# A change to a kernel

A Trainium2 kernel in raw Bass. Each change is traced through the code before it is run; then its result is given, and at the end why.

## The inputs

From the reference program:

~~~python
D_MODEL = 1024
BATCH = 1
SEQ = 256
DEPTH = 1
N_MEM = 256
EPS = 1e-6
NEG = -1e30
A_HEADS = 16
A_HEAD_DIM = 64
A_WIDTH = A_HEADS * A_HEAD_DIM
MOBA_BLOCK = 256
MOBA_TOPK = 3
MOBA_Q_CHUNK = 32
ROPE_THETA = 10000.0
B_HEADS = 8
B_KEY_DIM = 128
B_VAL_DIM = D_MODEL // B_HEADS
B_KEY_WIDTH = B_HEADS * B_KEY_DIM
B_VAL_WIDTH = B_HEADS * B_VAL_DIM
HGRN_CHUNK = 64
X_HEADS = 4
X_HEAD_DIM = D_MODEL // X_HEADS
FFN_HIDDEN = ((8 * D_MODEL + 3 * 256 - 1) // (3 * 256)) * 256
IN_WIDTHS = (A_WIDTH, A_WIDTH, A_WIDTH, B_KEY_WIDTH, B_KEY_WIDTH, B_VAL_WIDTH, B_VAL_WIDTH, D_MODEL, D_MODEL)
IN_WIDTH = A_WIDTH * 3 + B_KEY_WIDTH * 2 + B_VAL_WIDTH * 2 + D_MODEL * 2
DEPTH_2 = 2
CTX_LEN = 256
GRID_W = 64
N_MIXERS = 2
N_LAYERS_A = (DEPTH_2 + 1) // 2
N_LAYERS_B = DEPTH_2 // 2
BRANCH_WIDTH = D_MODEL
DA_HEAD_DIM = 64
DA_HEADS = BRANCH_WIDTH // (2 * DA_HEAD_DIM)
DA_QK_WIDTH = DA_HEADS * 2 * DA_HEAD_DIM
DA_IN_WIDTH = 2 * DA_QK_WIDTH + 2 * BRANCH_WIDTH
def setup_inputs(seed=0):
    out = dict(first_inputs(seed))
    for name, value in second_inputs(seed + 1).items():
        if name != "x":
            out[name + "_2"] = value
    return out
def setup_inputs(seed=0):
    import zlib
    import numpy as np
    out = dict(_drawn_inputs(seed))
    spreads = {}
    factors = {'norm_mix_g': 5.298,
     'hgrn_lb_logits': 2.695,
     'hgrn_norm_g': 7.691,
     'norm_x_g': 8.0,
     'norm_mem_g': 8.0,
     'norm_ffn_g': 3.948,
     'final_norm_g': 2.808,
     'ada_b_2': 2.678,
     'post_g_2': 2.721,
     'a_subln_g_2': 3.35,
     'b_qk_g_2': 8.0}
    for name, (base, spread) in spreads.items():
        noise = np.random.default_rng([zlib.crc32(name.encode()), seed]).standard_normal(out[name].shape)
        drawn = base * np.exp(spread * noise) if base else spread * noise
        out[name] = __import__('jax').numpy.asarray(drawn.astype(out[name].dtype))
    for name, factor in factors.items():
        out[name] = (out[name] * factor).astype(out[name].dtype)
    return out
~~~

## The kernel

This version passes the check below. Parts that the changes do not touch are left out, as marked.

~~~python
import math
from contextlib import ExitStack
import numpy as np
import concourse.bass as bass
from concourse import mybir
F32 = mybir.dt.float32
F32R = mybir.dt.float32r
I32 = mybir.dt.int32
U32 = mybir.dt.uint32
ALU = mybir.AluOpType
ACT = mybir.ActivationFunctionType
AX_X = mybir.AxisListType.X
P = 128
T = 256
D = 1024
DT = D // P
# ... lines 17 to 43 left out
RAW, HL, LOOK = 7, 4, 3
NLIN = 3
def program(nc, dram, out_dram):
    ctx = ExitStack()
    with ctx:
# ... lines 49 to 58 left out
        w_hi = place("w_hi", [P, HL, DT * P], F32R)
        w_lo = place("w_lo", [P, HL, DT * P], F32R)
# ... lines 61 to 88 left out
        Q, K = slab("Q", 3, [DT, T]), slab("K", 4, [DT, T])
# ... lines 90 to 107 left out
        X2, XC = slab("X2", 0, [DT, T]), slab("XC", 1, [DT, T])
        WH, WL = slab("WH", 12, [2, DT, T], F32R), slab("WL", 3, [2, DT, T], F32R)
# ... lines 110 to 112 left out
        Q2, K2 = slab("Q2", 10, [DT, 2 * T]), slab("K2", 8, [DT, 2 * T])
        V2 = slab("V2", 6, [4, D])
# ... lines 115 to 125 left out
        lin = [psum(f"lin{i}") for i in range(NLIN)]
# ... lines 127 to 133 left out
        w_hi_ready, w_lo_ready = sem("w_hi_ready"), sem("w_lo_ready")
# ... lines 135 to 137 left out
        lin_out = [sem(f"lin_out{i}") for i in range(NLIN)]
# ... lines 139 to 149 left out
        op_hi, op_ready = sem("op_hi"), sem("op_ready")
        u_ready = sem("u_ready")
        res_ready = sem("res_ready")
        half_done = sem("half_done")
# ... lines 154 to 171 left out
        steps = []
        tiles = []
        n_lin = [0]
        n_split = [0]
        n_z = [0]
        rot_uses = []
        stage_last = {}
        lin_of = {}
        pending = []
        defer = [False]
# ... lines 182 to 188 stand in the diff
                while k < kts and part != 1:
                    n = min(DT, kts - k)
                    tile = {"stage": stage, "t": tt, "k": k, "n": n, "kind": kind, "i": len(tiles)}
                    tile["s"] = n_split[0]
                    n_split[0] += 1
                    tiles.append(tile)
                    pieces.append(tile)
                    k += n
            g = n_lin[0]
            n_lin[0] += 1
            stage_last[stage] = g
            slot = len(rot_uses)
            if evac[0] == "silu":
                rot_uses.append(("lin", g + 1))
                n_gate[0] += 1
            elif evac[0] == "zgate":
                n_z[0] += 1
                rot_uses.append(("z", n_z[0]))
            if part == 0:
# ... lines 208 to 214 stand in the diff
                s["sq"] = new_sq(evac[3], 0, None, width // P, 1)
                lin_sq[0] = s["sq"]
            s["later"] = defer[0]
            steps.append(("lin", s))
            lin_of[stage, t] = g
            if defer[0]:
                pending.append(s)
        def together(stage, ts):
            members = [s for kind, s in steps if kind == "lin" and (s["stage"], s["t"]) in [(stage, t) for t in ts]]
            members = members[-len(ts):]
            for s in members:
                s["members"] = members
        def operand(H, L, wide=False, ops=None):
            return {"H": H, "L": L, "wide": wide, "ops": ops}
        def new_norm(n_in, W, bank=None):
            n = n_norm[0]
            n_norm[0] += 1
            return {"n": n, "inv": 1.0 / n_in, "w": W, "bank": bank or sum_bank, "own": bank is not None}
        def new_sq(N, k, src, tts, K):
# ... lines 234 to 237 left out
            return {"N": N, "k": k, "src": src, "tts": tts, "K": K, "m": m}
# ... lines 239 to 244 left out
        def own_sums():
            while own_late:
                steps.append(("sqmm", own_late.pop(0)))
        def sq_step(N, k, src, K=DT, after=None, kind="sq"):
            s = new_sq(N, k, src, N["w"] // P, K)
            s["after"] = after
            s["pos"] = n_split[0]
            if kind == "sq":
                steps.append(("sq", s))
                return
            if k:
                steps.append(("sqmm", N["late"]))
            N["late"] = s
            steps.append(("sqa", s))
        def rt_step(N):
            if "late" in N:
                steps.append(("sqmm", N["late"]))
            steps.append(("rt", {"N": N, "n": N["n"], "tts": N["w"] // P}))
        def bc_step(N):
            N["r"] = n_bc[0]
            n_bc[0] += 1
            steps.append(("bc", {"N": N, "n": N["n"], "r": N["r"], "tts": N["w"] // P, "w": N["w"]}))
        def bc_with(N):
            lin_s = steps[-1][1]
            bc_step(N)
            lin_s["bc"] = steps.pop()[1]
        def gain_step(k, src, gain, H, L, after=None, pos=None):
            n_op[0] += 1
# ... lines 273 to 275 left out
        def shift_step(N, layer, st, src, H, L, pos=None):
            first = n_op[0]
            n_op[0] += DT
            n_hi[0] += DT
            for k in range(0, DT, 2):
                steps.append(("shift", {"N": N, "layer": layer, "st": st, "src": src, "H": H, "L": L, "op0": first,
                                        "hi0": n_hi[0] - DT, "u0": n_u[0], "pos": n_split[0] if pos is None else pos,
                                        "k0": k}))
            n_u[0] += DT
# ... lines 285 to 291 left out
        n_norm, n_sq, n_bc, n_op, n_hi, n_u, n_res, n_gate, n_half = ([0] for _ in range(9))
# ... lines 293 to 311 left out
                    tile = {"stage": "ada", "t": n, "k": 0, "n": DT, "kind": "ada", "i": len(tiles), "a": n}
# ... lines 313 to 317 left out
        def ada_turn(g):
            steps.append(("adaturn", {"g": g}))
# ... lines 320 to 362 left out
        ops = []
# ... lines 364 to 369 left out
        def feat8(stage, op, evac, width=T, kts=DT, fill=None):
# ... lines 371 to 426 left out
        def fill_w():
            gate_pieces()
            for _ in range(3):
                if todo:
                    n, t, ev, feat = todo.pop(0)
# ... lines 432 to 443 left out
        ops = []
# ... lines 445 to 470 left out
        for i in range(2 * ROUNDS):
# ... lines 472 to 480 left out
            if kv:
                n, t, ev, feat = kv.pop(0)
# ... lines 483 to 500 left out
        ops = []
        for pr, N in enumerate(hg_norms):
# ... lines 503 to 516 left out
        def residual(stage, op, kts, gain, H, L, beside=None, ada_each=0):
            N = new_norm(D, T)
            ops = []
# ... lines 520 to 540 left out
        def q_x():
            lin_step("q_x", q_todo.pop(0), DT, True, op3, T, ("R", QX, N3))
# ... lines 543 to 545 left out
        def head_x(h):
# ... lines 547 to 554 left out
            return {"units": [u], "blocks": [(0, 0), (128, 256), (256, 128), (384, 384)], "out": (0, 128), "pv": pv,
                    "copies": [(slice(0, 512), probsT, slice(0, 512))], "first": True, "last": True,
                    "evac": ("split", [(CH[:, 2 * h + dv, :], CL[:, 2 * h + dv, :], slice(dv * 256, dv * 256 + 256))
# ... lines 558 to 563 left out
        N4, op4 = residual("wo_x", operand(CH, CL), DT, "norm_ffn", NH, NL)
        steps.append(("silu_c", {}))
        NP = [new_norm(D, T), new_norm(D, T)]
        for t in range(FT):
            if 2 <= t < 2 + 2 * DT:
                ada_some(1)
            if t == 2 + DT + 1:
                ada_turn(0)
            elif t == 2 + 2 * DT + 1:
                ada_turn(1)
            def gate():
                lin_step("gate", t, DT, True, op4, T, ("silu", None, N4))
            def up():
                lin_step("up", t, DT, True, op4, T, ("up", None, N4))
# ... lines 578 to 582 left out
            if 4 <= t < 4 + DT:
                sq_step(NP[1], t - 4, XC[:, t - 4, :], DT, "ctx", "late")
            elif t == 4 + DT:
                rt_step(NP[1])
        ops_c = []
        ffn_done = n_split[0]
        ctx_pieces = []
        def ctx_norm(t):
            if t == 0:
                bc_step(NP[1])
                at = len(steps)
                shift_step(NP[1], 0, 1, XC, WH, WL, ffn_done)
                ops_c.extend(n_op[0] - DT + k + 1 for k in range(DT))
                ctx_pieces.extend(steps[at:])
                del steps[at:]
            elif ctx_pieces:
# ... lines 599 to 616 stand in the diff
            lin_step(stage, t, DT, True, W2, 2 * T, ("act", dst))
# ... lines 618 to 628 stand in the diff
        assert ada_at[0] == DT * ADA_GROUPS
        combo_da, unit_da = len(combos), len(units)
        def head_da(h):
            made = []
            vh = [V2[:, i, h * 128:h * 128 + 128] for i in range(4)]
            for part in range(3):
                us = []
                for s in range(2):
                    qq = Q2[64 * s:64 * s + 64, h, :]
                    kk_ = K2[64 * s:64 * s + 64, h, :]
                    if part < 2:
                        segs = [(0, 512, None)]
                        mm = [(0, 512, qq[:, part * 128:part * 128 + 128], kk_, True, True)]
# ... lines 642 to 646 left out
                if part < 2:
                    blocks = [(kt * 128, kt * 128) for kt in range(4)]
                    copies = [(slice(0, 512), wideT[h % 2][:, :, part * 128:part * 128 + 128], None)]
# ... lines 650 to 653 left out
                if part == 2:
# ... lines 655 to 657 left out
                made.append({"units": us, "blocks": blocks, "out": (0, 128), "pv": pv, "copies": copies, "head": h,
                             "first": True, "last": True, "evac": ("copy", Q2[:, h, :], 512), "need_v": h // 2 * 2})
# ... lines 660 to 663 left out
        def sub_norm(h):
            N = new_norm(P, 512)
            sub.append(N)
            sq_step(N, 0, Q2[:, h, :], 1, ("heads", heads_before + h + 1), "late")
        def sub_apply(h):
            bc_step(sub[h])
            n_res[0] += 1
            steps.append(("headn", {"N": sub[h], "dst": Q2[:, h, :], "gain": ("subln", 0), "res_n": n_res[0],
                                    "heads": heads_before + h + 1}))
        z_early = []
        def gate_early(t):
            z_early.append(t)
            lin_step("z_2", t, DT, True, W2, 2 * T, ("act", K2))
        def fill_da():
            h, part = divmod(fills[0], 3)
            fills[0] += 1
            if part == 1 and h >= 1:
                sub_norm(h - 1)
            elif part == 2 and h >= 1:
                rt_step(sub[h - 1])
            nxt = h + 1
            if part == 0 and nxt < DA_HEADS:
                rope_2(Q2, nxt)
# ... lines 687 to 701 left out
        def gate_half(st, t):
            half = slice(st * T, (st + 1) * T)
# ... lines 704 to 720 left out
        def out_half(st, t):
            half = slice(st * T, (st + 1) * T)
# ... lines 723 to 727 left out
        def add_y(st, k):
            res = XC if st else X2
# ... lines 730 to 762 left out
        for t, N in enumerate(q_norms):
# ... lines 764 to 794 left out
        for part in range(2):
# ... lines 796 to 821 left out
        def fill_gq():
            t, part = divmod(fills_3[0], 2)
# ... lines 824 to 847 left out
        splits = [t for t in tiles if t["kind"] == "split"]
        assert n_norm[0] <= 40
        done_groups = seen_rt = seen_bc = seen_c = 0
        for kind, s in steps:
# ... lines 852 to 866 left out
        def after_lin(eng, g):
            for b in range(NLIN):
                uses = len(range(b, g + 1, NLIN))
                if uses:
                    eng.wait_ge(lin_out[b], uses)
        def lin_done(eng, s):
            if s["part"] == 0:
                eng.wait_ge(half_done, s["half"])
            else:
                eng.wait_ge(w_used, s["pos"])
        def source_ready(eng, after, first):
# ... lines 878 to 889 left out
            elif after[0] == "heads":
                eng.wait_ge(heads_out, after[1])
        def half_views(i):
            grp, r = divmod(i, ROUNDS)
            half = 1 << (r - 1)
            cutv = lambda a: a.rearrange("p h (b c) -> p (h b) c", c=2 * half)
            hs = slice(4 * grp, 4 * grp + 4)
            return half, cutv(decF[:, :, :]), cutv(decB[:, :, :]), cutv(qb[:, hs, :]), cutv(kh[:, hs, :]), \
# ... lines 898 to 902 left out
        def rot_free(eng, slot):
            if slot >= 2:
                kind, n = rot_uses[slot - 2]
                if kind == "rope":
                    eng.wait_ge(roped, n)
                elif kind == "z":
                    eng.wait_ge(gate_used, n)
                else:
                    eng.wait_ge(lin_out[n % NLIN], n // NLIN + 1)
        block = ctx.enter_context(nc.Block())
        @block.sync
        def _(sp):
# ... lines 915 to 919 left out
            def load(tile):
                i = tile["i"]
                if i >= RAW:
                    old = tiles[i - RAW]
                    if old["kind"] == "split":
                        sp.wait_ge(w_hi_ready, old["s"] + 1)
                        sp.wait_ge(w_lo_ready, old["s"] + 1)
# ... lines 927 to 929 left out
                sp.dma_start(raw[:, i % RAW, 0:n], dram[tile["stage"]][tile["t"], :, tile["k"] * P:tile["k"] * P + n])\
# ... lines 931 to 933 left out
            for k in range(0, DT, 2):
                sp.wait_ge(res_ready, last_res - DT + k + 2)
                sp.dma_start(out_dram[:, k:k + 2, :], X2[:, k:k + 2, :]).then_inc(stored, 16)
            sp.wait_ge(stored, 16 * DT // 2)
        @block.tensor
        def _(pe):
            seen_op = []
            def setup(s):
                pe.wait_ge(tables, 2)
                pe.wait_ge(ms_ready, 1)
                nc.tensor.matmul(sum_bank[:, 0:2], ones[0:64, :], lamt[0:64, 0:2], start=True, stop=True)\
                    .then_inc(tables_pe, 1)
            begun = []
            def linear(s):
# ... lines 948 to 960 stand in the diff
                if g >= NLIN:
                    pe.wait_ge(lin_out[g % NLIN], g // NLIN)
                if s["stage"] in ("br_attn", "wo_x"):
                    pe.wait_ge(heads_out, s["groups"])
                if s["stage"] == "w_out":
                    after_lin(pe, stage_last["br_hgrn"])
                if s["stage"] == "ffn_out":
                    after_lin(pe, stage_last["up"])
                op, W = s["op"], s["w"]
                H, L, wide = op["H"], op["L"], op["wide"]
                new = op["ops"] is not None and op not in seen_op
                if new:
                    seen_op.append(op)
                two_streams = len(H.shape) == 4
                def moving(X, k):
                    return (X[:, :, k, :] if wide else X[:, 0, k, :]) if two_streams else X[:, k, :]
                def tokens(X, k, tt):
                    if two_streams:
                        return X[:, tt // 2, k, tt % 2 * P:(tt % 2 + 1) * P]
                    return X[:, k, tt * P:(tt + 1) * P]
                for tile in s["pieces"]:
                    pe.wait_ge(w_hi_ready, tile["s"] + 1)
                    pe.wait_ge(w_lo_ready, tile["s"] + 1)
                    slot = tile["s"] % HL
                    if not s["feat"]:
                        continue
                    for k in range(tile["n"]) if ks is None else ks:
                        wh = w_hi[:, slot, k * P:(k + 1) * P]
                        wl = w_lo[:, slot, k * P:(k + 1) * P]
                        kk = tile["k"] + k
                        first, final = kk == 0, kk == s["kts"] - 1
                        if new:
                            pe.wait_ge(op_ready, op["ops"][kk])
                        if "gates" in s:
                            pe.wait_ge(gate_used, s["gates"] + kk + 1)
                        nc.tensor.matmul(bank[:, 0:W], wh, moving(H, kk), start=first, stop=False)
                        nc.tensor.matmul(bank[:, 0:W], wh, moving(L, kk), start=False, stop=False)
                        last = nc.tensor.matmul(bank[:, 0:W], wl, moving(H, kk), start=False, stop=final)
                    if ks is None or ks[-1] == DT - 1:
                        last.then_inc(w_used, 1)
                if s["feat"]:
                    return
                slot = s["first_slot"]
# ... lines 1004 to 1010 stand in the diff
                    o = bank[:, tt % 2 * 2 * P:(tt % 2 + 1) * 2 * P]
                    for k in range(DT):
                        wh = w_hi[:, slot:slot + 2, k * P:(k + 1) * P]
                        wl = w_lo[:, slot:slot + 2, k * P:(k + 1) * P]
                        xh, xl = tokens(H, k, tt), tokens(L, k, tt)
                        nc.tensor.matmul(o, xh, wh, start=(k == 0), stop=False)
                        nc.tensor.matmul(o, xh, wl, start=False, stop=False)
                        last = nc.tensor.matmul(o, xl, wh, start=False, stop=(k == DT - 1))
                if s["part"] == 0:
                    last.then_inc(half_done, 1)
                else:
                    last.then_inc(w_used, 2)
            def side_by_side(members):
# ... lines 1024 to 1033 stand in the diff
                def moving(X, k):
                    if len(X.shape) == 4:
                        return X[:, :, k, :] if wide else X[:, 0, k, :]
                    return X[:, k, :]
                for k in range(DT):
                    if op["ops"] is not None:
                        pe.wait_ge(op_ready, op["ops"][k])
                    if "gates" in first:
                        pe.wait_ge(gate_used, first["gates"] + k + 1)
                    for s in members:
                        slot = s["pieces"][0]["s"] % HL
                        bank = lin[s["g"] % NLIN]
                        wh = w_hi[:, slot, k * P:(k + 1) * P]
                        wl = w_lo[:, slot, k * P:(k + 1) * P]
                        nc.tensor.matmul(bank[:, 0:W], wh, moving(H, k), start=k == 0, stop=False)
                        nc.tensor.matmul(bank[:, 0:W], wh, moving(L, k), start=False, stop=False)
                        last = nc.tensor.matmul(bank[:, 0:W], wl, moving(H, k), start=False, stop=k == DT - 1)
                        if k == DT - 1:
                            last.then_inc(w_used, 1)
            def adamm(s):
# ... lines 1054 to 1056 left out
                for half, tile in enumerate(s["pair"]):
                    landed(pe, tile)
                for half, tile in enumerate(s["pair"]):
                    for b in range(2):
                        r0 = 32 * (2 * half + b)
                        last = nc.tensor.matmul(ada_bank[s["g"]][r0:r0 + 32, :], silu_c[:, s["k"], :],
                                                raw[:, tile["i"] % RAW, b * 512:(b + 1) * 512],
                                                start=s["k"] == 0, stop=s["k"] == DT - 1)
                    last.then_inc(ada_used, 1)
            def adaturn(s):
# ... lines 1067 to 1069 left out
                for i in range(4):
                    last = nc.tensor.transpose(o_bank[:, i * P:(i + 1) * P], adaT[:, i * P:(i + 1) * P], ident[:, :])
                last.then_inc(ada_turned, 1)
            def sq(s):
                own, bank = s["N"]["own"], s["N"]["bank"]
                pe.wait_ge(sq2_ready if own else sq_ready, s["m"] + 1)
                c0 = s["N"].get("col", 0)
# ... lines 1077 to 1086 left out
                for tt in range(s["tts"]):
                    src = sqr2[:, s["m"] % 4, tt * P:(tt + 1) * P] if own else sqr[:, s["m"] % 2, tt * P:(tt + 1) * P]
                    last = nc.tensor.matmul(bank[:, c0 + 2 * tt:c0 + 2 * tt + 2], src, ones[:, 0:2], start=(s["k"] == 0 and tt == 0),
                                            stop=(s["k"] == s["K"] - 1 and tt == s["tts"] - 1))
                last.then_inc(sq2_used if own else sq_used, 1)
            def bc(s):
# ... lines 1093 to 1098 left out
                for tt in range(s["tts"]):
                    last = nc.tensor.matmul(s["N"]["bank"][:, tt * P:(tt + 1) * P],
                                            rt[:, s["n"], tt:tt + 1].broadcast_to([P, P]), ident[:, :],
                                            start=True, stop=True)
                last.then_inc(bc_ready, 1)
            def score(u):
# ... lines 1105 to 1121 left out
                for c0, w, q_, k_, st, sp_ in u["mm"]:
                    last = nc.tensor.matmul(u["bank"][:, c0:c0 + w], q_, k_, start=st, stop=sp_)
                last.then_inc(scored, 1)
            def transp(cb):
# ... lines 1126 to 1130 left out
                for c0, d0 in cb["blocks"]:
                    last = nc.tensor.transpose(pt_bank[:, d0:d0 + P], src[:, c0:c0 + P], ident[:, :])
                last.then_inc(transposed, 1)
            def values(cb):
                pe.wait_ge(pt_ready, cb["c"] + 1)
                if "need_v" in cb:
                    after_lin(pe, lin_of["v_2", cb["need_v"]])
                if cb["first"] and cb["g0"]:
                    pe.wait_ge(heads_out, cb["g0"])
                r0, m = cb["out"]
                for c0, w, v_, b, st, sp_ in cb["pv"]:
                    moving = probsT[:, cb["c"] % 2, b[0]:b[0] + b[1]] if isinstance(b, tuple) else b
                    last = nc.tensor.matmul(o_bank[r0:r0 + m, c0:c0 + w], v_, moving, start=st, stop=sp_)
                last.then_inc(pv_done, 1)
            def hform(s):
# ... lines 1146 to 1156 left out
                for h in range(4):
# ... lines 1158 to 1162 left out
                    if r <= LEVELS:
                        for tt in range(2):
                            last = nc.tensor.matmul(b[:, o + tt * P:o + (tt + 1) * P], kv_[:, tt * P:(tt + 1) * P],
                                                    qv[:, tt * P:(tt + 1) * P], start=True, stop=True)
                    else:
                        last = nc.tensor.matmul(b[:, o:o + P], kv_[:, 0:P], qv[:, P:2 * P], start=True, stop=True)
                last.then_inc(hg_scored, 1)
            def hvalues(s):
                grp = s["grp"]
                after_lin(pe, stage_last["g_b"])
                pe.wait_ge(hg_taken, (grp + 1) * (LEVELS + 2))
                for h in range(4):
                    hh = 4 * grp + h
                    b = sc_bank[h // 2]
                    o = (h % 2) * 256
                    v_ = [ib[:, i, hh * P:(hh + 1) * P] for i in range(2)]
                    nc.tensor.matmul(b[:, o:o + P], v_[0], probs[:, h // 2, o:o + P], start=True, stop=True)
                    nc.tensor.matmul(b[:, o + P:o + 2 * P], v_[0], probs[:, 2, h * P:(h + 1) * P], start=True, stop=False)
                    last = nc.tensor.matmul(b[:, o + P:o + 2 * P], v_[1], probs[:, h // 2, o + P:o + 2 * P],
# ... lines 1182 to 1188 stand in the diff
                    do[kind](s)
        @block.gpsimd
        def _(pool):
            nc.gpsimd.memset(mhalf[:, :], -0.5).then_inc(pool_const, 1)
            pool.wait_ge(pool_const, 1)
            for kind, s in steps:
                if kind == "rt":
                    pool.wait_ge(ms_ready, s["i"] + 1)
                    n, w = s["n"], s["tts"]
                    if "many" in s:
# ... lines 1199 to 1205 left out
                if kind == "rope" and s["r"] < roped_a:
                    after_lin(pool, s["after_g"])
                    rot_free(pool, s["slot"])
                    for p0 in range(0, P, 2 * s["half"]):
                        h0, h1 = p0 + s["half"], p0 + 2 * s["half"]
                        ins = nc.gpsimd.tensor_copy(rot[h0:h1, s["slot"] % 2, 0:T], s["dst"][p0:h0, :])
                    ins.then_inc(rot_half, 1)
                if kind == "load_mem":
                    pool.wait_ge(sq_ready, DT)
                    pool.wait_ge(op_ready, DT)
# ... lines 1216 to 1237 left out
                if kind == "hform" and s["r"] >= 2:
# ... lines 1239 to 1241 left out
                    half, _f, Bv, _q, kv_, _qd, kd = half_views(i)
                    w = 2 * half if i < 4 else half
                    nc.gpsimd.tensor_tensor(kd[:, :, 0:w], kv_[:, :, 0:w], Bv[:, :, 0:w], ALU.mult).then_inc(hg_k, 1)
        @block.scalar
        def _(act):
# ... lines 1247 to 1253 left out
            def split(upto, stream):
                for i in range(split_done[0], min(upto, len(splits))):
                    tile = splits[i]
                    if tile["i"] >= stream + RAW - 3:
                        return
                    landed(act, tile)
                    if i >= HL:
                        act.wait_ge(w_used, i - HL + 1)
                    n = tile["n"] * P
                    scal.copy(w_hi[:, i % HL, 0:n], raw[:, tile["i"] % RAW, 0:n]).then_inc(w_hi_ready, 1)
                    split_done[0] = i + 1
            def setup(s):
# ... lines 1266 to 1279 left out
            def silu(s):
                if s["evac"][0] == "silu":
                    after_lin(act, s["g"])
                    r = rot[:, s["slot"] % 2, 0:s["w"]]
                    scal.activation(r, r, ACT.Silu).then_inc(silu_done, 1)
            def square(s, src, W):
                m = s["m"]
                if s["N"]["own"]:
                    if m >= 4:
                        act.wait_ge(sq2_used, m - 3)
                    scal.activation(sqr2[:, m % 4, 0:W], src, ACT.Square).then_inc(sq2_ready, 1)
# ... lines 1291 to 1293 left out
                dst = sqr[:, m % 2, 0:W]
# ... lines 1295 to 1297 left out
            def sq(s):
                source_ready(act, s["after"], s["k"] == 0)
                square(s, s["src"], s["N"]["w"])
            def linear(s):
                g, ev, t, W = s["g"], s["evac"], s["t"], s["w"]
                bank = lin[g % NLIN]
                free = lin_out[g % NLIN]
                if ev[0] == "act":
                    lin_done(act, s)
                    scal.copy(ev[1][:, t, 0:W], bank[:, 0:W]).then_inc(free, 1)
                elif ev[0] == "tok":
# ... lines 1309 to 1315 stand in the diff
                        act.wait_ge(rt_ready, ev[3]["rti"] + 1)
                        for tt in range(2) if s["part"] is None else [s["part"]]:
                            ins = scal.activation(ev[1][:, tt, cs], bank[:, tt * 2 * P:(tt + 1) * 2 * P], ACT.Copy,
                                                  scale=rt[:, n, tt:tt + 1])
                        ins.then_inc(free, 1)
                elif ev[0] == "silu" and not s["later"]:
                    silu(s)
                elif ev[0] == "zgate":
                    lin_done(act, s)
                    rot_free(act, s["slot"])
                    scal.activation(rot[:, s["slot"] % 2, 0:W], bank[:, 0:W], ACT.Silu).then_inc(free, 1)
                elif ev[0] == "qk3":
                    lin_done(act, s)
                    square(s["sq"], bank[:, 0:W], W)
                    scal.activation(ev[1][:, t, 0:W], bank[:, 0:W], ACT.Copy, scale=col(*ev[2])).then_inc(free, 1)
            def zgate(s):
                after_lin(act, s["g"])
                rot_free(act, s["slot"])
                if "heads" in s:
                    scal.activation(rot[:, s["slot"] % 2, 0:s["w"]], s["raw"][:, s["t"], :], ACT.Tanh, scale=0.5).then_inc(silu_2, 1)
                else:
                    scal.activation(rot[:, s["slot"] % 2, 0:s["w"]], s["raw"][:, s["t"], :], ACT.Silu).then_inc(silu_2, 1)
# ... lines 1338 to 1343 left out
            def gain(s):
                act.wait_ge(cols_in, 16)
                source_ready(act, "mem" if s["gain"] == "norm_mem" else s["after"], s["k"] == 0)
                if s["pos"]:
                    act.wait_ge(w_used, s["pos"])
                scal.activation(s["H"], s["src"], ACT.Copy, scale=col(s["gain"], s["k"])).then_inc(op_hi, 1)
            def shift(s):
                if s["pos"]:
                    act.wait_ge(w_used, s["pos"])
                for k in range(s["k0"], s["k0"] + 2):
                    act.wait_ge(u_ready, s["u0"] + k + 1)
                    scal.activation(s["H"][:, s["st"], k, :], probs[:, k % 2, 0:T], ACT.Identity,
                                    bias=ada[:, 24 * s["layer"] + k, s["st"]:s["st"] + 1]).then_inc(op_hi, 1)
            def rope(s):
                if s["after_g"] is not None:
# ... lines 1359 to 1361 left out
                r, hf = s["slot"], s["half"]
# ... lines 1363 to 1368 left out
            def score(u):
# ... lines 1370 to 1373 left out
                for j, (c0, w, mask) in enumerate(u["segs"]):
                    dst = probs[:, i % 4, c0:c0 + w]
                    ins = scal.activation(dst, dst if mask is not None else u["bank"][:, c0:c0 + w], ACT.Exp,
                                          bias=stat[:, 0, i % 4, j:j + 1],
                                          scale=u["scale"] if u["rt"] is None else stat[:, 3, i % 4, 0:1],
                                          accum_out=stat[:, 1, i % 4, j:j + 1])
                ins.then_inc(exped, 1)
            def transp(cb):
# ... lines 1382 to 1384 left out
                for src, dst, cs in cb["copies"]:
                    src = pt_bank[:, src]
                    if cs is not None:
# ... lines 1388 to 1394 left out
                    a = 4 * s["grp"] + 2 * j
                    scal.copy(qb[:, a:a + 2, :], sc_bank[j][:, :].rearrange("p (h t) -> p h t", h=2))\
                        .then_inc(hg_out, 1)
            do = {"setup": setup, "lin": linear, "sq": sq, "sqa": sq, "gain": gain, "shift": shift, "score_exp": score,
                  "transp": transp, "rope": rope, "gates": gates_, "hvalues": hvalues,
                  "silu_c": silu_c_, "adaout": adaout, "zgate": zgate, "evac": silu}
            pos = stream = 0
            for kind, s in steps:
                if kind == "lin":
                    for tile in s["pieces"]:
                        split(pos + LOOK, tile["i"])
# ... lines 1406 to 1412 stand in the diff
                        stream = s["stream"]
                if kind in do:
                    do[kind](s)
        @block.vector
        def _(dve):
            chained = [0]
            split_done = [0]
            vec = nc.vector
            def chain(ins):
                chained[0] += 1
                ins.then_inc(dve_chain, 1)
                dve.wait_ge(dve_chain, chained[0])
            def split(upto, stream):
                for i in range(split_done[0], min(upto, len(splits))):
                    tile = splits[i]
                    if tile["i"] >= stream + RAW - 3:
                        return
                    landed(dve, tile)
                    dve.wait_ge(w_hi_ready, i + 1)
                    if i >= HL:
                        dve.wait_ge(w_used, i - HL + 1)
                    n = tile["n"] * P
                    vec.tensor_sub(w_lo[:, i % HL, 0:n], raw[:, tile["i"] % RAW, 0:n],
                                   w_hi[:, i % HL, 0:n].bitcast(F32)).then_inc(w_lo_ready, 1)
                    split_done[0] = i + 1
            def setup(s):
# ... lines 1439 to 1475 left out
            def linear(s):
                if not s["later"]:
                    evacuate(s)
            def evacuate(s):
                if "bc" in s:
                    bc(s["bc"])
                g, ev, t, W = s["g"], s["evac"], s["t"], s["w"]
                bank = lin[g % NLIN]
# ... lines 1484 to 1487 left out
                if ev[0] == "R":
                    vec.tensor_mul(ev[1][:, t, :], bank[:, 0:W], r_of(ev[2], W)).then_inc(free, 1)
                elif ev[0] == "silu":
                    rot_free(dve, s["slot"])
                    vec.tensor_mul(rot[:, s["slot"] % 2, 0:W], bank[:, 0:W], r_of(ev[2], W)).then_inc(free, 1)
# ... lines 1493 to 1498 left out
                elif ev[0] == "zgate":
                    O_, H, L = ev[1:]
# ... lines 1501 to 1503 left out
                    two_parts(H[:, t, :], L[:, t, :], r).then_inc(gate_used, 1)
                elif ev[0] == "gate_a":
                    dve.wait_ge(gates_ready, ab_gates)
                    vec.scalar_tensor_tensor(ga[:, t, :], ga[:, t, :], 1.0, bank[:, 0:W], ALU.add, ALU.mult).then_inc(free, 1)
# ... lines 1508 to 1513 left out
                elif ev[0] == "add":
                    dve.wait_ge(x_again, 16)
                    vec.tensor_add(ev[1][:, t, :], ev[1][:, t, :], bank[:, 0:W]).then_inc(free, 1)
            def zgate(s):
# ... lines 1518 to 1525 left out
                two_parts(s["H"][:, t, :], s["L"][:, t, :], r).then_inc(gate_used, 1)
# ... lines 1527 to 1537 left out
            def bc(s):
                N = s["N"]
                dve.wait_ge(bc_ready, s["r"] + 1)
                vec.tensor_copy(rstd[:, s["r"] % 2, 0:s["w"]], N["bank"][:, 0:s["w"]]).then_inc(rstd_ready, 1)
# ... lines 1542 to 1547 left out
            def gain(s):
                dve.wait_ge(op_hi, s["hi"])
                vec.scalar_tensor_tensor(s["L"], s["src"], col(s["gain"], s["k"]), s["H"].bitcast(F32), ALU.mult,
                                         ALU.subtract).then_inc(op_ready, 1)
            def shift(s):
                r = r_of(s["N"], T)
                j0, st = 24 * s["layer"], s["st"]
                if s["pos"]:
                    dve.wait_ge(w_used, s["pos"])
                dve.wait_ge(transposed, s["combos"])
                if s["op0"]:
                    dve.wait_ge(op_ready, s["op0"])
                k0 = s["k0"]
# ... lines 1561 to 1564 left out
                for k in range(k0, k0 + (3 if k0 == DT - 2 else 2)):
                    if k < DT:
                        if k >= 2:
                            dve.wait_ge(op_ready, s["op0"] + k - 1)
                        vec.scalar_tensor_tensor(probs[:, k % 2, 0:T], s["src"][:, k, :], coef[:, 0, k:k + 1], r,
                                                 ALU.mult, ALU.mult).then_inc(u_ready, 1)
                    if k:
                        j = k - 1
                        dve.wait_ge(op_hi, s["hi0"] + k)
                        vec.scalar_tensor_tensor(s["L"][:, st, j, :], probs[:, j % 2, 0:T], ada[:, j0 + j, st:st + 1],
                                                 s["H"][:, st, j, :].bitcast(F32), ALU.add, ALU.subtract)\
                            .then_inc(op_ready, 1)
# ... lines 1577 to 1584 left out
            def post(s):
                k, st = s["k"], s["st"]
                r = r_of(s["N"], T)
                if k == 0:
                    after_lin(dve, s["g"])
                    j0 = 24 * s["layer"]
                    if s["res_n"] > 1:
                        dve.wait_ge(res_ready, s["res_n"] - 1)
# ... lines 1593 to 1597 left out
                vec.tensor_add(s["res"][:, k, :], s["res"][:, k, :], u).then_inc(res_ready, 1)
            def final(s):
# ... lines 1600 to 1602 left out
                vec.scalar_tensor_tensor(X2[:, k, :], hres[:, k, :], col("final", k), r_of(s["N"], T), ALU.mult,
                                         ALU.mult).then_inc(res_ready, 1)
            def headn(s):
# ... lines 1606 to 1614 left out
                dve.wait_ge(res_ready, s["res_n"])
# ... lines 1616 to 1623 left out
            def hgate(s):
# ... lines 1625 to 1629 left out
                two_parts(HH[:, two, :], HLo[:, two, :], qb[:, two, :]).then_inc(op_ready, 1)
# ... lines 1631 to 1640 left out
            def score(u):
# ... lines 1642 to 1706 left out
            def hform(s):
# ... lines 1708 to 1722 left out
                half, Fv, Bv, qv, kv_, qd, _kd = half_views(i)
                lo = 0 if i < 4 or r == 1 else half
                vec.scalar_tensor_tensor(qd[:, :, lo:2 * half], qv[:, :, lo:2 * half], sc, Fv[:, :, lo:2 * half],
# ... lines 1726 to 1728 left out
                nb = 4 * T // (2 * half)
                end1 = Fv[:, :, half - 1:half].broadcast_to([P, nb, half])
                end2 = Fv[:, :, 2 * half - 1:2 * half].broadcast_to([P, nb, half])
# ... lines 1732 to 1735 left out
                chain(vec.tensor_mul(Bv[:, :, 0:half], Bv[:, :, 0:half], end2))
                dve.wait_ge(hg_qk, i + 1)
                vec.tensor_mul(Fv[:, :, half:2 * half], Fv[:, :, half:2 * half], end1).then_inc(hg_dec, 1)
# ... lines 1739 to 1756 left out
                ins.then_inc(hg_taken, 1)
            do = {"setup": setup, "lin": linear, "rt": rt_, "bc": bc, "cosr": cosr, "gain": gain, "shift": shift,
                  "post": post, "final": final, "headn": headn, "hgate": hgate, "hpre": hpre, "score_exp": score, "pscale": prob,
                  "values_out": values, "rope": rope, "hprep": hprep, "fmix": fmix, "hform": hform, "htake": htake, "evac": evacuate,
                  "adaturn": adaput, "zgate": zgate}
            pos = stream = 0
            for kind, s in steps:
                if kind == "lin":
                    for tile in s["pieces"]:
                        split(pos + LOOK, tile["i"])
# ... lines 1767 to 1773 stand in the diff
                        stream = s["stream"]
                if kind in do:
                    do[kind](s)
def tiled(w):
    k, n = w.shape
    return np.ascontiguousarray(w.reshape(k // P, P, n // P, P).transpose(2, 1, 0, 3).reshape(n // P, P, k))
def feature_major(x):
    return np.ascontiguousarray(x.T.reshape(DT, P, -1).transpose(1, 0, 2))
def constants():
    p = np.arange(P)
# ... lines 1784 to 1787 left out
    for r in range(1, LEVELS + 1):
        half = 1 << (r - 1)
        s_, t_ = p[:, None], p[None, :]
        masks[:, r - 1] = (s_ // (2 * half) == t_ // (2 * half)) & (s_ // half % 2 == 0) & (t_ // half % 2 == 1)
    inv = np.power(f32(10000.0), -np.arange(0, A_HD, 2, dtype=f32) / f32(A_HD)).astype(f32)
    tab = np.zeros((P, 4, T), f32)
    tok = np.arange(T)
    for j, hd in ((0, DA_HD), (2, GQ_HD)):
        axis = hd // 2
        fr = np.power(f32(10000.0), -np.arange(0, axis, 2, dtype=f32) / f32(axis)).astype(f32)
        ang = np.concatenate([(tok // 64).astype(f32)[:, None] * fr, (tok % 64).astype(f32)[:, None] * fr], -1)
# ... lines 1799 to 1802 left out
def kernel(**inputs):
# ... lines 1804 to 1811 left out
    for name, v in (("norm_mix", a["norm_mix_g"]), ("hgrn", a["hgrn_norm_g"]), ("norm_x", a["norm_x_g"]),
                    ("norm_mem", a["norm_mem_g"]), ("norm_ffn", a["norm_ffn_g"]), ("final", a["final_norm_g"]),
# ... lines 1814 to 1818 left out
    put("invfreq", const.pop("invfreq").reshape(1, P))
# ... lines 1820 to 1852 left out
~~~

## The check

Each version is built for the chip and then run in the instruction-level simulator with its race detector on. The run must end, and the outputs must be finite and agree with the reference within bounds. A version can fail by a data race, a semaphore race, a deadlock, NaN or inf, wrong values, a read of memory that it has not written, or a refusal by the build. The simulator fills memory that was never written with NaN and refuses most reads of bytes that still belong to an earlier tile.

## Change 1, to the kernel above

~~~diff
--- before.py
+++ after.py
@@ -182,7 +182,7 @@
         def evac_pending():
             while pending:
                 steps.append(("evac", pending.pop(0)))
-        def lin_step(stage, t, kts, feat, op, width, evac, kind="split", part=None):
+        def lin_step(stage, t, kts, feat, op, width, evac, kind="split", part=None, which=None):
             pieces = []
             for tt in ([t] if feat else [t, t + 1]):
                 k = 0
@@ -208,7 +208,7 @@
                 n_half[0] += 1
             pos = n_split[0]
             s = {"g": g, "pieces": pieces, "feat": feat, "op": op, "w": width, "evac": evac, "part": part,
-                 "t": t, "stage": stage, "pos": pos, "kind": kind, "kts": kts, "half": n_half[0],
+                 "which": part if which is None else which, "t": t, "stage": stage, "pos": pos, "kind": kind, "kts": kts, "half": n_half[0],
                  "slot": slot, "z": n_z[0], "gate": n_gate[0], "first_slot": None if feat or kind != "split" else (pos - 2) % HL}
             assert feat or (pos % 2 == 0)
             if evac[0] == "qk3":
@@ -599,18 +599,7 @@
                 steps.append(ctx_pieces.pop(0))
         N5, _ = residual("ffn_out", operand(FH, FL), FT, None, None, None, ctx_norm, ada_each=1)
         steps.append(("ahead", {}))
-        rt_step(N5)
-        ada_turn(2)
-        bc_step(N5)
-        for k in range(DT):
-            n_res[0] += 1
-            steps.append(("final", {"N": N5, "k": k, "res_n": n_res[0]}))
-            sq_step(NP[0], k, X2[:, k, :], DT, ("res", n_res[0]))
-        rt_step(NP[0])
-        bc_step(NP[0])
-        shift_step(NP[0], 0, 0, X2, WH, WL)
-        ops2 = [n_op[0] - DT + k + 1 for k in range(DT)]
-        W2 = operand(WH, WL, True, ops2)
+        W2 = operand(WH, WL, True)
         def rope_2(dst, t):
             rope_step(dst[:, t, 0:T], 32, tab2[:, 0, :], tab2[:, 1, :], lin_of["q_2" if dst is Q2 else "k_2", t])
         def wide_2(stage, t, dst):
@@ -618,11 +607,35 @@
         def values_2(t):
             for part in range(2):
                 lin_step("v_2", t, DT, False, W2, 2 * T, ("tok", V2, t, None), "split", part)
-        wide_2("q_2", 0, Q2)
-        wide_2("k_2", 0, K2)
-        steps[-1][1]["members"] = steps[-2][1]["members"] = [steps[-2][1], steps[-1][1]]
+        def held_back(emit):
+            emit()
+            return steps.pop()
+        def context(lin_s, ks, tts=None):
+            steps.append(("context", {"s": lin_s[1], "ks": ks, "tts": tts, "op": max(ops_c)}))
+        q0 = held_back(lambda: wide_2("q_2", 0, Q2))
+        k0 = held_back(lambda: wide_2("k_2", 0, K2))
+        v0 = held_back(lambda: lin_step("v_2", 0, DT, False, W2, 2 * T, ("tok", V2, 0, None), "split", 0, 1))
+        rt_step(N5)
+        ada_turn(2)
+        context(q0, range(DT))
+        bc_step(N5)
+        for k in range(DT):
+            n_res[0] += 1
+            steps.append(("final", {"N": N5, "k": k, "res_n": n_res[0]}))
+            context(k0, [k])
+            sq_step(NP[0], k, X2[:, k, :], DT, ("res", n_res[0]))
+        steps.append(("ahead", {"more": 1}))
+        rt_step(NP[0])
+        context(v0, range(DT), [2])
+        bc_step(NP[0])
+        context(v0, range(DT), [3])
+        shift_step(NP[0], 0, 0, X2, WH, WL)
+        W2["ops"] = [n_op[0] - DT + k + 1 for k in range(DT)]
+        q0[1]["members"] = k0[1]["members"] = [q0[1], k0[1]]
+        q0[1]["context"] = k0[1]["context"] = v0[1]["context"] = True
+        steps += [v0, q0, k0]
         rope_2(Q2, 0)
-        values_2(0)
+        lin_step("v_2", 0, DT, False, W2, 2 * T, ("tok", V2, 0, None), "split", 1, 0)
         rope_2(K2, 0)
         wide_2("q_2", 1, Q2)
         roped_2 = [n_rope[0]]
@@ -948,13 +961,43 @@
                 if "members" in s:
                     if s is s["members"][0]:
                         side_by_side(s["members"])
-                else:
+                elif "context" not in s:
                     products(s, range(DT // 2, DT) if s["g"] in begun else None)
                 if "bc" in s:
                     bc(s["bc"])
             def begin(s):
                 begun.append(s["g"])
                 products(s, range(DT // 2))
+            def context(c):
+                s, H, L = c["s"], c["s"]["op"]["H"], c["s"]["op"]["L"]
+                bank = lin[s["g"] % NLIN]
+                if c["ks"][0] == 0:
+                    pe.wait_ge(lin_out[s["g"] % NLIN], s["g"] // NLIN)
+                    pe.wait_ge(op_ready, c["op"])
+                    for tile in s["pieces"]:
+                        pe.wait_ge(w_hi_ready, tile["s"] + 1)
+                        pe.wait_ge(w_lo_ready, tile["s"] + 1)
+                if s["feat"]:
+                    slot = s["pieces"][0]["s"] % HL
+                    for k in c["ks"]:
+                        wh = w_hi[:, slot, k * P:(k + 1) * P]
+                        wl = w_lo[:, slot, k * P:(k + 1) * P]
+                        nc.tensor.matmul(bank[:, T:2 * T], wh, H[:, 1, k, :], start=k == 0, stop=False)
+                        nc.tensor.matmul(bank[:, T:2 * T], wh, L[:, 1, k, :], start=False, stop=False)
+                        nc.tensor.matmul(bank[:, T:2 * T], wl, H[:, 1, k, :], start=False, stop=k == DT - 1)
+                    return
+                slot = s["first_slot"]
+                for tt in c["tts"]:
+                    o = bank[:, tt % 2 * 2 * P:(tt % 2 + 1) * 2 * P]
+                    for k in c["ks"]:
+                        wh = w_hi[:, slot:slot + 2, k * P:(k + 1) * P]
+                        wl = w_lo[:, slot:slot + 2, k * P:(k + 1) * P]
+                        xh, xl = (X[:, 1, k, tt % 2 * P:(tt % 2 + 1) * P] for X in (H, L))
+                        nc.tensor.matmul(o, xh, wh, start=(k == 0), stop=False)
+                        nc.tensor.matmul(o, xh, wl, start=False, stop=False)
+                        last = nc.tensor.matmul(o, xl, wh, start=False, stop=(k == DT - 1))
+                    if tt == 3:
+                        last.then_inc(half_done, 1)
             def products(s, ks):
                 g = s["g"]
                 bank = lin[g % NLIN]
@@ -1004,7 +1047,7 @@
                 if s["part"] is None:
                     tts = range(2)
                 elif two_streams:
-                    tts = range(2 * s["part"], 2 * s["part"] + 2)
+                    tts = range(2 * s["which"], 2 * s["which"] + 2)
                 else:
                     tts = [s["part"]]
                 for tt in tts:
@@ -1024,10 +1067,12 @@
                 first = members[0]
                 op, W = first["op"], first["w"]
                 H, L, wide = op["H"], op["L"], op["wide"]
+                if "context" in first:
+                    W, wide = T, False
                 if op["ops"] is not None:
                     seen_op.append(op)
                 for s in members:
-                    if s["g"] >= NLIN:
+                    if s["g"] >= NLIN and "context" not in first:
                         pe.wait_ge(lin_out[s["g"] % NLIN], s["g"] // NLIN)
                     pe.wait_ge(w_hi_ready, s["pieces"][0]["s"] + 1)
                     pe.wait_ge(w_lo_ready, s["pieces"][0]["s"] + 1)
@@ -1182,7 +1227,7 @@
                                             start=False, stop=True)
                     if h % 2:
                         last.then_inc(hg_pv, 1)
-            do = {"setup": setup, "lin": linear, "begin": begin, "sq": sq, "sqmm": sq, "bc": bc, "score_mm": score, "transp": transp,
+            do = {"setup": setup, "lin": linear, "begin": begin, "sq": sq, "sqmm": sq, "bc": bc, "score_mm": score, "transp": transp, "context": context,
                   "values": values, "hform": hform, "hvalues": hvalues, "adamm": adamm, "adaturn": adaturn}
             for kind, s in steps:
                 if kind in do:
@@ -1309,7 +1354,7 @@
                     lin_done(act, s)
                     cs = slice(t * P, (t + 2) * P)
                     if ev[3] is None:
-                        a = 0 if s["part"] is None else 2 * s["part"]
+                        a = 0 if s["part"] is None else 2 * s["which"]
                         scal.copy(ev[1][:, a:a + 2, cs], bank[:, :].rearrange("p (t n) -> p t n", t=2)).then_inc(free, 1)
                     else:
                         n = ev[3]["n"]
@@ -1406,7 +1451,7 @@
                         pos += tile["kind"] == "split"
                         stream = tile["i"] + 1
                 elif kind == "ahead":
-                    split(pos + LOOK, stream)
+                    split(pos + LOOK + s.get("more", 0), stream)
                 else:
                     split(pos + LOOK - 1, stream)
                     if kind == "adamm":
@@ -1767,7 +1812,7 @@
                         pos += tile["kind"] == "split"
                         stream = tile["i"] + 1
                 elif kind == "ahead":
-                    split(pos + LOOK, stream)
+                    split(pos + LOOK + s.get("more", 0), stream)
                 else:
                     split(pos + LOOK - 1, stream)
                     if kind == "adamm":
~~~

### Trace

1. The diff, hunk by hunk.
   - `lin_step` gains `which`, and each step stores `"which": part if which is None else which`.
   - The block after `ffn_out` is rebuilt. `W2` is made without `ops`. `q0`, `k0` and `v0` are created by `held_back` before `rt_step(N5)`. "context" steps are threaded through the final norm. `shift_step(NP[0], 0, 0, X2, WH, WL)` follows, then `steps += [v0, q0, k0]`, then the part 1 call for `v_2`.
   - PE: `linear` skips products for context steps. The new `context(c)` writes `lin` banks from `H[:, 1]` and `L[:, 1]`, and increments `half_done`.
   - PE: `products` uses `which`. `side_by_side` narrows W to T and skips the bank wait for context members. The dispatch table gains "context".
   - ACT: the `tok` evacuation takes its row offset from `which`.
   - ACT and DVE: the "ahead" split takes an extra `more`.

2. Numbering. Let n be `n_split[0]` after `ffn_out`, and G the next `n_lin[0]`. `held_back` runs `emit()` and returns `steps.pop()`; only the list entry is taken back, and the counters keep their advance. Thus q0 is g=G with tile s=n, k0 is G+1 with tile n+1, and v0 is G+2 with tiles n+2 and n+3 (feat False, part 0, so t and t+1). After the three calls `n_split[0]` is n+4. The part 1 call makes no tile because of `part != 1`, so its pos is n+4 and its `first_slot` is (n+2)%4, the same as v0's. That agrees.

3. Banks: G, G+1 and G+2 modulo 3 are three different banks. Does a context product overwrite an unevacuated bank? `if c["ks"][0] == 0:` waits `lin_out[s["g"] % NLIN]` for g//3. For k0 that happens at k=0, and for k=1..7 the bank is already held. For v0 the [2] and [3] calls both begin at k=0, so the wait repeats harmlessly. This closes.

4. Does the later `start=True` on columns 0:T in `side_by_side` destroy columns T:2T? The Trainium skill's PSUM page states that the first matmul of a group clears written-bits over the whole 2 KiB bank, not the data. The context groups for q0 and k0 have ended with k=7 before `side_by_side` starts, and nothing accumulates onto T:2T afterwards. In v0's bank, tt=2 ends before tt=3 starts. The values survive.

5. Are the four weight tiles split in time? At the first "ahead", `split(pos + LOOK, stream)` covers up to n+3 tiles, so n, n+1 and n+2. The second, with `more` 1, reaches n+4 tiles. Tile n+3 needs `w_used` >= n+3-4+1 = n, which all earlier tiles supply. The stream limit is `stream + RAW - 3`, or stream+4; consecutive tile indices give at most stream+3. The v0 context comes after the second "ahead", so its wait for n+4 splits can be met.

6. Half counter: v0 has part 0, so `n_half` rises by one and `lin_done` waits for `half_done` at that count. The context step with tt == 3 increments it on its last matmul, and `linear` adds none for v0. One increment for one wait; this agrees. Rows: `which`=1 makes a = 2, matching tt 2 and 3; part 1 with `which`=0 covers rows 0 and 1.

7. Context operands: `H[:, 1]` and `L[:, 1]` are written by the earlier `ctx_norm` shift with st=1, and `op_ready` >= `max(ops_c)` covers the last of them. Stream 0 is read only by `side_by_side` after `op_ready` at `op["ops"][k]`; `W2["ops"]` is filled while the program is being built, before the engine functions run. Ordered.

8. `w_used` order on PE: q0 and k0 add one each in `side_by_side`, and v_2 part 1 adds 2. The context products add nothing to `w_used`. Before q0 the count can therefore reach n at most, since each split tile gives one increment and `lin_done` compares it with `pos`.

9. The removed and moved lines change where `n_split[0]` stands when `shift_step` is called. That function stores `"pos": n_split[0] if pos is None else pos`. In the old order it ran before `wide_2("q_2", 0, Q2)`, so pos was n. In the new order it runs after the three `held_back` calls with no `pos` argument, so pos is n+4. The context shift was handed `ffn_done` explicitly; this call gets nothing.

10. Who waits on that value? In ACT's `shift`: `if s["pos"]: act.wait_ge(w_used, s["pos"])`. In DVE's `shift`: `dve.wait_ge(w_used, s["pos"])`. Both wait for `w_used` >= n+4 before producing k=0 of stream 0.

11. Can `w_used` reach n+4 first? The increments to n+1 and n+2 come from `last.then_inc(w_used, 1)` in `side_by_side` at k=7. Before its first matmul that function waits `pe.wait_ge(op_ready, op["ops"][k])` with k=0, and `ops[0]` is `n_op[0] - DT + 1`, the first `op_ready` of this very shift. The last two come from v_2 part 1, which stands behind `side_by_side` on PE. So DVE and ACT wait for PE's products, and PE waits for DVE's shift output. Neither can move, for any timing.

12. Could something break this circle? `held_back` does not restore `n_split`. PE has only the context steps between, none of which touches `w_used`. The pass over `steps` at lines 852 to 866 is partly left out; nothing printed rewrites `pos`. The `sq_step` entries also store `n_split[0]` as pos, now n+4, but no printed line reads it and the verdict does not need it.

13. Weighing: banks, halves, split counts and operand waits hold by the lines traced. The circular wait between the shift's `w_used` >= n+4 and the products that need its `op_ready` is certain on every schedule and comes before any output is stored. The forecast is a deadlock.

Verdict before the run: it deadlocks (chance of passing: 4 in 100).

### Result

The version deadlocked.

~~~text
DeadlockException: Deadlock detected!
simulate(): machine quiescent with 52 timeline(s) still parked — deadlock:
  core 0 I-10936: parked on SemWait { wait: SyncWait { sync_type: semaphore, id: 134, ant_name: Some("ms_ready"), wait_mode: sem_ge_imm, wait_value: Some(12), wait_reg: None }, receive_overhead_ns: 35 }
  core 0 I-12448: parked on SemWait { wait: SyncWait { sync_type: semaphore, id: 109, ant_name: Some("w_used"), wait_mode: sem_ge_imm, wait_value: Some(200), wait_reg: None }, receive_overhead_ns: 4 }
  core 0 I-16032: parked on SemWait { wait: SyncWait { sync_type: semaphore, id: 109, ant_name: Some("w_used"), wait_mode: sem_ge_imm, wait_value: Some(200), wait_reg: None }, receive_overhead_ns: 11 }
[cut]
~~~

## Trying a fix

Steps 9 to 11 found it. The two parks on `w_used` >= 200 fit ACT's and DVE's `shift`, waiting for n+4, so n is 196. The park on `ms_ready` >= 12 matches Pool's `rt` wait and is a consequence. The repair must restore n, the count after `ffn_out`; `ffn_done` is too early.

~~~diff
--- before.py
+++ after.py
@@ -608,4 +608,5 @@
             for part in range(2):
                 lin_step("v_2", t, DT, False, W2, 2 * T, ("tok", V2, t, None), "split", part)
+        down_done = n_split[0]
         def held_back(emit):
             emit()
@@ -630,5 +631,5 @@
         bc_step(NP[0])
         context(v0, range(DT), [3])
-        shift_step(NP[0], 0, 0, X2, WH, WL)
+        shift_step(NP[0], 0, 0, X2, WH, WL, down_done)
         W2["ops"] = [n_op[0] - DT + k + 1 for k in range(DT)]
         q0[1]["members"] = k0[1]["members"] = [q0[1], k0[1]]
~~~

The shift again waits for 196, which `ffn_out` alone supplies, so `side_by_side` gets its operands and the circle opens. Stream 0 is still written only after every `ffn_out` product. The next splits keep their order: tile n+4 needs `w_used` n+1, which q0 gives. Half counts and banks agree. The remaining risk is other uses hidden behind the first stall; it looks small. Chance of passing: 86 in 100.

The patched version passed the check.

The run confirms that the deadlock is gone; the patched version was not run on a chip. The patch cures the fault and keeps every context step in its place. The forecast's "which `ffn_out` alone supplies" is false: 196 counts all split tiles so far, and `ffn_out` only completes it. The printed lines do not bear out that the repair must restore n and that "`ffn_done` is too early": DVE's `bc` waits for `bc_ready`, which PE raises behind every `ffn_out` product, and ACT's part of the shift waits for DVE's `u_ready`. With `ffn_done` the shift would thus still follow those products, though no run tried it.

## Why change 1 failed

The rule that decides the case is in `shift_step`: `n_split[0] if pos is None else pos` takes the count of tiles created so far, not of tiles whose products stand earlier in `steps`. `held_back` makes the two differ by four. Before the change the shift was created ahead of `wide_2("q_2", 0, Q2)`, so creation order and step order agreed and the default was right.

The waits are real semaphore waits, so a chip would hang too (not run); the Trainium skill's page on debugging hangs names unsatisfiable waits as a cause.

The trace in hindsight. The trace's forecast was right. Steps 9 to 11 decided it and hold.

Step 7 is false in "Stream 0 is read only by `side_by_side`": part 1 of `v_2`, with `which` 0, reads it through `tokens` as `X[:, tt // 2, k, ...]`, and later wide products read it too. Step 12 is false in "PE has only the context steps between": `ada_turn(2)`, the `bc` steps and the `sq` matmuls stand there as well. Neither touches the cycle.

Step 12 left open the unseen pass over `steps` and the `pos` stored by `sq_step`; the patched version leaves both as they were and passes, so neither is the cause.

To carry over. When a generator's steps are created early and emitted later, check every counter the creation advances, and each later default that reads such a counter as a wait value, for a wait on work queued behind it.
